# A change to a kernel

A Trainium2 kernel in Tile. Each change is traced through the code before it is run; then its result is given, and at the end why.

## The inputs

From the reference program:

~~~python
D_MODEL = 2048
BATCH = 1
SEQ = 512
DEPTH = 1
D_HGRN = D_MODEL // 2
HGRN_HEAD_DIM = 128
HGRN_HEADS = D_HGRN // HGRN_HEAD_DIM
D_CONV = D_MODEL - D_HGRN
D_MIX = D_HGRN + D_CONV
CONV_WIDTH = 3
CHUNK = 64
D_FF = -(-8 * D_MODEL // (3 * 256)) * 256
EPS = 1e-6
SPLIT_SIZES = (D_HGRN, D_HGRN, D_HGRN, D_HGRN, D_HGRN, D_CONV, D_CONV, D_CONV)
D_IN_PROJ = sum(SPLIT_SIZES)
SPLIT_OFFSETS = [int(o) for o in np.cumsum(SPLIT_SIZES)[:-1]]
kernel_name = "bidir_hgrn2_shortconv_hybrid"
_drawn_inputs = setup_inputs
def setup_inputs(seed: int = 0) -> dict:
    key = jax.random.key(seed)
    ks = jax.random.split(key, 12)
    f32 = jnp.float32
    nrm = lambda k, shape, fan_in: jax.random.normal(k, shape, f32) * (fan_in ** -0.5)
    return {
        "x": jax.random.normal(ks[0], (BATCH, SEQ, D_MODEL), f32),
        "attn_norm_w": 1.0 + 0.02 * jax.random.normal(ks[1], (DEPTH, D_MODEL), f32),
        "w_in": nrm(ks[2], (DEPTH, D_MODEL, D_IN_PROJ), D_MODEL),
        "lb_fwd": 0.1 * jax.random.normal(ks[3], (DEPTH, D_HGRN), f32),
        "lb_bwd": 0.1 * jax.random.normal(ks[4], (DEPTH, D_HGRN), f32),
        "hgrn_norm_w": 1.0 + 0.02 * jax.random.normal(ks[5], (DEPTH, D_HGRN), f32),
        "conv_w": nrm(ks[6], (DEPTH, CONV_WIDTH, D_CONV), CONV_WIDTH),
        "w_out": nrm(ks[7], (DEPTH, D_MIX, D_MODEL), D_MIX),
        "ffn_norm_w": 1.0 + 0.02 * jax.random.normal(ks[8], (DEPTH, D_MODEL), f32),
        "w_gate_up": nrm(ks[9], (DEPTH, D_MODEL, 2 * D_FF), D_MODEL),
        "w_down": nrm(ks[10], (DEPTH, D_FF, D_MODEL), D_FF),
        "final_norm_w": 1.0 + 0.02 * jax.random.normal(ks[11], (D_MODEL,), f32),
    }
def setup_inputs(seed=0):
    import zlib
    import numpy as np
    out = dict(_drawn_inputs(seed))
    spreads = {}
    factors = {'hgrn_norm_w': 7.588, 'ffn_norm_w': 4.744, 'final_norm_w': 2.903}
    for name, (base, spread) in spreads.items():
        noise = np.random.default_rng([zlib.crc32(name.encode()), seed]).standard_normal(out[name].shape)
        drawn = base * np.exp(spread * noise) if base else spread * noise
        out[name] = __import__('jax').numpy.asarray(drawn.astype(out[name].dtype))
    for name, factor in factors.items():
        out[name] = (out[name] * factor).astype(out[name].dtype)
    return out
~~~

## The kernel

This version passes the check below.

~~~python
import math
from contextlib import ExitStack
import concourse.bass as bass
import concourse.tile as tile
from concourse import mybir
F32 = mybir.dt.float32
F32R = mybir.dt.float32r
I32 = mybir.dt.int32
AF = mybir.ActivationFunctionType
ALU = mybir.AluOpType
PSUM = bass.MemoryType.PSUM
DRAM = bass.MemoryType.DRAM
P = 128
T = 512
DM = 2048
KT = DM // P
NH = 8
NCV = 8
WORK, WORK2 = 2, 1
CG = 3
DFF = 5632
FT = DFF // P
EPS = 1e-6
H = T // 2
QW = 8 * P
NJ = [8, 8, 6]
PDELAY, PRATE = 4, 4
PLAIN = [(), (1, 2, 4), (), ()]
RAWB, HLB = 4, 5
SPN, TPN, HPN = 39, 9, 19
C_ATT, C_LBF, C_LBB, C_HN, C_CV, C_FFN, C_FIN = 0, 16, 24, 32, 40, 64, 80
NSM = 96
def vap(t, off, dims):
    a = t[:]
    return bass.AP(a.tensor, a.offset + off, [list(a.ap[0])] + [list(d) for d in dims])
class K:
    def __init__(self, ctx, tc):
        self.tc, self.nc, self.ctx = tc, tc.nc, ctx
        self.n = 0
        self.const = self.pool(ctx, "const", 1)
        self.wp = self.pool(ctx, "wp", 3)
        self.dp = self.pool(ctx, "dp", 1, DRAM)
    def pool(self, ctx, name, bufs, space=None, **kw):
        if space is not None:
            kw["space"] = space
        return ctx.enter_context(self.tc.tile_pool(name=name, bufs=bufs, **kw))
    def nm(self, s):
        self.n += 1
        return f"{s}_{self.n}"
    def slot(self, dt=F32, pool=None):
        return (pool or self.tp).tile([P, T], dt, tag="s", name=self.nm("s"))
    def bank(self, tag):
        return self.ps.tile([P, T], F32, tag=tag, name=self.nm(tag), bufs=self.banks[tag])
    def constants(self, small):
        nc = self.nc
        c = self.const
        self.mhalf = c.tile([P, 4], F32, name="mhalf")
        nc.vector.memset(self.mhalf, -0.5)
        warm = c.tile([P, 4], F32, name="warm")
        nc.scalar.activation(warm, self.mhalf, AF.Sigmoid)
        self.sm = c.tile([P, NSM], F32, name="sm")
        nc.scalar.dma_start(out=self.sm, in_=small)
        self.ones = c.tile([P, P], F32, name="ones")
        nc.gpsimd.memset(self.ones, 1.0)
        self.ident = c.tile([P, P], F32, name="ident")
        self.block_diag(self.ident, 1)
    def block_diag(self, e, B):
        nc = self.nc
        n = P // B
        nc.gpsimd.affine_select(e, self.ones, [[-B, n], [0, B]], ALU.is_ge, 0.0, 0, 1)
        nc.gpsimd.affine_select(e, e, [[B, n], [0, B]], ALU.is_ge, 0.0, B - 1, -1)
    def rec_constants(self):
        nc, pool = self.nc, self.const
        self.masks = self.dp.tile([7, P, P], I32, name="masks")
        prev = self.ident
        for lb in range(7):
            if lb < 6:
                e = self.slot()[:, :P]
                self.block_diag(e, 2 << lb)
            else:
                e = self.ones
            m = self.slot(I32)[:, :P]
            nc.vector.tensor_tensor(out=m, in0=e, in1=prev, op=ALU.subtract)
            nc.sync.dma_start(out=self.masks[lb], in_=m)
            prev = e
        tmp = self.slot()
        d, base, ex, rs = [tmp[:, i * 16:(i + 1) * 16] for i in range(4)]
        lb = self.sm[:, C_LBF:C_LBF + 16]
        nc.vector.tensor_tensor(out=d, in0=lb, in1=lb, op=ALU.subtract)
        nc.vector.memset(base, math.e)
        nc.gpsimd.tensor_tensor(out=ex, in0=base, in1=d, op=ALU.pow)
        nc.vector.reciprocal(out=rs, in_=ex)
        nc.vector.tensor_tensor(out=ex, in0=ex, in1=rs, op=ALU.mult)
        self.lb = pool.tile([P, 16], F32, name="lb")
        nc.vector.tensor_tensor(out=self.lb, in0=ex, in1=ex, op=ALU.subtract)
        self.omlb = pool.tile([P, 16], F32, name="omlb")
        nc.vector.tensor_scalar(out=self.omlb, in0=self.lb, scalar1=-1.0, scalar2=1.0,
                                op0=ALU.mult, op1=ALU.add)
    def sub(self, out, a, b):
        self.nc.vector.tensor_tensor(out=out, in0=a, in1=b, op=ALU.subtract)
    def add(self, out, a, b):
        self.nc.vector.tensor_tensor(out=out, in0=a, in1=b, op=ALU.add)
    def mul(self, out, a, b):
        self.nc.vector.tensor_tensor(out=out, in0=a, in1=b, op=ALU.mult)
    def split(self, hi, lo, src):
        self.nc.scalar.copy(hi, src)
        self.sub(lo, src, hi.bitcast(F32))
    def split_scaled(self, hi, lo, src, w):
        self.nc.scalar.activation(hi, src, AF.Copy, scale=w)
        self.nc.vector.scalar_tensor_tensor(out=lo, in0=src, scalar=w, in1=hi.bitcast(F32),
                                            op0=ALU.mult, op1=ALU.subtract)
    def hl(self, src, w=None, pool=None):
        pool = pool or self.sp
        hi, lo = self.slot(F32R, pool), self.slot(F32R, pool)
        if w is None:
            self.split(hi, lo, src)
        else:
            self.split_scaled(hi, lo, src, w)
        return hi, lo
    def load(self, dram, n=DM, pieces=1):
        raw = self.wp.tile([P, DM], F32, tag="raw", name=self.nm("raw"), bufs=RAWB)
        c = n // pieces
        for i in range(pieces):
            s = slice(i * c, (i + 1) * c)
            self.nc.sync.dma_start(out=raw[:, s], in_=dram[:, s])
        return raw
    def wsplit(self, src, n=QW, pieces=1):
        hi = self.wp.tile([P, QW], F32R, tag="hi", name=self.nm("hi"), bufs=HLB)
        lo = self.wp.tile([P, QW], F32R, tag="lo", name=self.nm("lo"), bufs=HLB)
        c = n // pieces
        for i in range(pieces):
            s = slice(i * c, (i + 1) * c)
            self.split(hi[:, s], lo[:, s], src[:, s])
        return hi, lo
    def weights(self, dram, n=DM, pieces=1):
        raw = self.load(dram, n, pieces)
        p = max(1, pieces * QW // n)
        return [self.wsplit(raw[:, c:min(c + QW, n)], min(QW, n - c), p) for c in range(0, n, QW)]
    def mm3(self, out, ahi, alo, bhi, blo, start, stop, **kw):
        mm = self.nc.tensor.matmul
        mm(out, ahi, bhi, start=start, stop=False, **kw)
        mm(out, ahi, blo, start=False, stop=False, **kw)
        mm(out, alo, bhi, start=False, stop=stop, **kw)
    def gemm(self, ws, act, tick=None):
        ps = self.bank("g")
        n = len(act)
        for i, (k, (ah, al)) in enumerate(act):
            hi, lo = ws[k // 8]
            s = slice((k % 8) * P, (k % 8 + 1) * P)
            self.mm3(ps, hi[:, s], lo[:, s], ah, al, i == 0, i == n - 1)
            if tick:
                tick()
        return ps
    def rstd_steps(self, sq, n, tn=T, plus=None, keep=None, over=None, fill=lambda n: None):
        nc = self.nc
        g = tn // P
        ps = self.bank("m")
        for i in range(g):
            nc.tensor.matmul(ps[:, i:i + 1], sq[:, i * P:(i + 1) * P], self.ones[:, 0:1],
                             start=True, stop=True)
        ms = self.const.tile([P, 4], F32, tag="rs_ms", name=self.nm("ms"), bufs=2)
        fill(3)
        if keep is not None:
            nc.vector.tensor_copy(out=keep, in_=ps[:, :g])
        if plus is not None:
            self.add(ms, ps[:, :g], plus)
        nc.vector.tensor_scalar(out=ms[:, :g], in0=ps[:, :g] if plus is None else ms, scalar1=1.0 / n, scalar2=EPS,
                                op0=ALU.mult, op1=ALU.add)
        rc = self.const.tile([P, 4], F32, tag="rs_rc", name=self.nm("rc"), bufs=2)
        nc.gpsimd.tensor_tensor(out=rc[:, :g], in0=ms[:, :g], in1=self.mhalf[:, :g], op=ALU.pow)
        if over is not None:
            nc.vector.reciprocal(out=ms[:, :g], in_=over[:, :g])
            self.mul(rc[:, :g], rc[:, :g], ms[:, :g])
        fill(2)
        diag = self.slot()
        nc.vector.tensor_tensor(
            out=vap(diag, 0, [[P, g], [1, P]]), in0=vap(self.ident, 0, [[0, g], [1, P]]),
            in1=vap(rc, 0, [[1, g], [0, P]]), op=ALU.mult)
        yield
        pb = self.bank("m")
        nc.tensor.matmul(pb[:, :tn], self.ones, diag[:, :tn], start=True, stop=True)
        yield rc, pb
    def stationary(self, Kt, B):
        kc = self.slot()
        self.nc.scalar.copy(vap(kc, 0, [[2 * B, T // (2 * B)], [B, 2], [1, B]]),
                            vap(Kt, 0, [[2 * B, T // (2 * B)], [T + B, 2], [1, B]]))
        return kc
    def recurrence(self, q, Kt, T1, V, res):
        nc = self.nc
        rp = self.rp
        Qt = rp.tile([P, 2, T], F32, tag="Q", name=self.nm("Q"))
        self.mul(Qt[:, 0, :], q, T1[:, 1, :])
        self.mul(Qt[:, 1, :], q, T1[:, 0, :])
        A = rp.tile([P, 4, T], F32, tag="A", name=self.nm("A"))
        kd = self.slot()
        self.add(kd, Kt[:, 0, :], Kt[:, 1, :])
        self.mul(kd, kd, q)
        kc = self.stationary(Kt, 1)
        yield
        yield
        dc = self.bank("m")
        for g in range(4):
            nc.tensor.matmul(dc[:, g:g + 1], kd[:, g * P:(g + 1) * P], self.ones[:, 0:1],
                             start=True, stop=True)
        Ad = vap(A, 0, [[T + P, 4], [1, P]])
        self.mul(Ad, vap(self.ident, 0, [[0, 4], [1, P]]), vap(dc, 0, [[1, 4], [0, P]]))
        Tl, n = T1, T
        for lb in range(9):
            B = 1 << lb
            if B < P:
                ps = self.bank("r")
                for g in range(4):
                    dims = [[2 * B, P // (2 * B)], [T + B, 2], [1, B]]
                    nc.tensor.matmul(ps[:, g * P:(g + 1) * P], kc[:, g * P:(g + 1) * P],
                                     vap(Qt, g * P, dims), start=True, stop=True)
            elif B == P:
                ps = self.bank("r")
                for g in range(4):
                    d = g % 2
                    t = g ^ 1
                    nc.tensor.matmul(ps[:, g * P:(g + 1) * P], Kt[:, d, g * P:(g + 1) * P],
                                     Qt[:, 1 - d, t * P:(t + 1) * P], start=True, stop=True)
            else:
                for d in range(2):
                    ps = self.bank("r")
                    tq = 256 * (1 - d)
                    for j in range(2):
                        s = 2 * d + j
                        nc.tensor.matmul(ps[:, j * 256:(j + 1) * 256],
                                         Kt[:, d, s * P:(s + 1) * P],
                                         Qt[:, 1 - d, tq:tq + 256], start=True, stop=True)
                    nc.scalar.copy(A[:, 2 * d:2 * d + 2, tq:tq + 256],
                                   vap(ps, 0, [[256, 2], [1, 256]]))
                break
            np_ = T // (2 * B)
            kap = vap(Kt, 0, [[T + B, 2], [2 * B, np_], [1, B]])
            self.mul(kap, kap, vap(Tl, 1, [[n - 1, 2], [2, np_], [0, B]]))
            if 2 * B < P:
                kc = self.stationary(Kt, 2 * B)
            qb = vap(Qt, 0, [[2 * B, np_], [1, B]])
            self.mul(qb, qb, vap(Tl, n + 1, [[2, np_], [0, B]]))
            qf = vap(Qt, T + B, [[2 * B, np_], [1, B]])
            self.mul(qf, qf, vap(Tl, 0, [[2, np_], [0, B]]))
            if B < P:
                Tn = rp.tile([P, 2, n // 2], F32, tag=f"T{n // 2}", name=self.nm("T"))
                self.mul(Tn, vap(Tl, 0, [[n, 2], [2, n // 2]]), vap(Tl, 1, [[n, 2], [2, n // 2]]))
                Tl, n = Tn, n // 2
                nc.vector.copy_predicated(Ad, vap(self.masks, lb * P, [[0, 4], [1, P]]),
                                          vap(ps, 0, [[P, 4], [1, P]]))
            else:
                nc.scalar.copy(vap(A, P, [[1280, 2], [384, 2], [1, P]]),
                               vap(ps, 0, [[256, 2], [128, 2], [1, P]]))
            yield
        yield
        po = self.bank("r")
        for s in range(4):
            nc.tensor.matmul(po, V(s), A[:, s, :], start=(s == 0), stop=(s == 3))
        res.append(po)
def body(tc, xT, small, wi, wp, wo, wg, wd, out):
    with ExitStack() as ctx:
        k = K(ctx, tc)
        k.constants(small)
        k.sp = k.pool(ctx, "sp", SPN)
        k.tp = k.pool(ctx, "tp", TPN)
        k.ps = k.pool(ctx, "ps", 1, PSUM)
        k.banks = {"g": 4, "r": 3, "m": 1}
        x1d = k.dp.tile([KT, P, T], F32, name="x1d")
        fd = k.dp.tile([4, 8, P, T], F32, name="fd")
        md = k.dp.tile([KT, P, T], F32, name="md")
        gd = k.dp.tile([NH, P, T], F32, name="gd")
        zd = k.dp.tile([3, P, T], F32, name="zd")
        vd = k.dp.tile([8, P, 256], F32, name="vd")
        hfd = k.dp.tile([3, 8, 7, P, T], F32, name="hfd")
        E = mybir.EngineType
        by_hand = {E.PE, E.DVE, E.Activation}
        k.R = k.slot(pool=k.sp)
        k.rk = k.const.tile([P, 4], F32, name="rk")
        k.rec_constants()
        k.xsum = k.const.tile([P, 4], F32, name="xsum")
        k.ssum = k.slot(pool=k.sp)
        with ExitStack() as hctx:
            k.hp = k.pool(hctx, "hp0", HPN)
            with tc.manual_schedule(engines=by_hand):
                hT, F, rest = start(k, xT, wi, wp, vd, zd)
                ws, zs = stream(k, hT, F, rest, xT, wp, gd, md, zd)
        with tc.manual_schedule(engines={E.PE}):
            mhl = heads(k, ctx, hT, ws, zs, wi, wp, gd, vd, md)
        forms, rho = out_proj(k, xT, mhl, wo, x1d, fd)
        with tc.manual_schedule(engines=by_hand):
            ffn(k, forms, fd, rho, wg, wd, hfd, x1d, out)
def start(k, xT, wi, wp, vd, zd):
    nc = k.nc
    col = lambda i: k.sm[:, i:i + 1]
    neg = k.const.tile([P, 8], F32, name="neg")
    nc.vector.tensor_scalar_mul(out=neg, in0=k.sm[:, C_ATT + 8:C_ATT + 16], scalar1=-1.0)
    hT, F = {}, {}
    order = [j + 4 * i for i in (0, 2, 1, 3) for j in range(4)]
    def forms(j, xa, xb):
        w = col(C_ATT + 8 + j)
        stt = nc.vector.scalar_tensor_tensor
        b11, b12, b21, b22 = xa[:, :H], xa[:, H:], xb[:, :H], xb[:, H:]
        nc.scalar.activation(xa, xa, AF.Copy, scale=col(C_ATT + j))
        yield
        k.sub(b11, b12, b11)
        stt(out=b22, in0=b22, scalar=neg[:, j:j + 1], in1=b11, op0=ALU.mult, op1=ALU.add)
        stt(out=b21, in0=b21, scalar=w, in1=b22, op0=ALU.mult, op1=ALU.add)
        yield
        todo = []
        for i, (name, src) in enumerate((("t1", b11), ("t2", b22), ("t4", b21))):
            f = k.slot(F32R, k.sp if 3 * j + i < 5 else k.hp)
            nc.scalar.copy(f[:, :H], src)
            F[name, j] = f[:, :H], f[:, H:]
            todo.append((f[:, H:], src, f[:, :H].bitcast(F32)))
        yield
        for t in todo:
            k.sub(*t)
    later = []
    def work(n):
        for _ in range(n):
            if later:
                if next(later[0], "end") == "end":
                    later.pop(0)
    raw = [[k.wp.tile([P, DM], F32, tag="raw", name=k.nm("raw"), bufs=RAWB) for _ in range(2)]
           for _ in range(2)]
    pss = [[k.bank(t) for t in "gggg"], [k.bank(t) for t in "rrrm"]]
    xs = {}
    for n, kt in enumerate(order):
        x = xs[kt] = k.slot(pool=k.hp if kt % 8 < 6 else None)
        nc.sync.dma_start(out=x, in_=xT[kt])
        if kt % 2 == 0:
            j = kt // 2
            s = slice((j % 4) * T, (j % 4 + 1) * T)
            d = slice((j % 2) * T, (j % 2 + 1) * T)
            for i in range(2):
                nc.sync.dma_start(out=raw[i][j // 4][:, s], in_=wi[i, j // 4, :, s])
        if kt % 4 == 0:
            w = [[k.wp.tile([P, QW], F32R, tag=t, name=k.nm(t), bufs=HLB) for t in ("hi", "lo")]
                 for _ in range(2)]
        hT[kt] = k.hl(x, col(C_ATT + kt))
        if kt % 2 == 0:
            for i in range(2):
                k.split(w[i][0][:, d], w[i][1][:, d], raw[i][j // 4][:, s])
        sq = k.slot() if n else k.ssum
        nc.scalar.activation(sq, x, AF.Square)
        if n > 1:
            k.add(k.ssum, k.ssum, before)
        before = sq
        work(WORK)
        e = slice((kt % 4) * 256, (kt % 4 + 1) * 256)
        for i in range(2):
            for t in range(4):
                s = slice(t * P, (t + 1) * P)
                k.mm3(pss[i][t][:, :256], hT[kt][0][:, s], hT[kt][1][:, s], w[i][0][:, e],
                      w[i][1][:, e], n == 0, n == KT - 1)
        if kt >= 8:
            later.append(forms(kt - 8, xs[kt - 8], xs[kt]))
    k.add(k.ssum, k.ssum, before)
    ws = k.weights(wp[0])
    held = []
    for i in range(2):
        for t in range(4):
            if t % 2 == 0:
                v = k.slot()
            h = v[:, (t % 2) * 256:(t % 2 + 1) * 256]
            if t % 2:
                nc.vector.tensor_copy(out=h, in_=pss[i][t][:, :256])
            else:
                nc.scalar.copy(h, pss[i][t][:, :256])
            held.append(h)
    act = [(kt, hT[kt]) for kt in range(KT)]
    rs = k.rstd_steps(k.ssum, DM, keep=k.xsum)
    def t3(j, x):
        h, l = [a[:, H:].bitcast(F32) for a in hT[j + 8]]
        nc.vector.scalar_tensor_tensor(out=x, in0=x, scalar=col(C_ATT + j), in1=h,
                                       op0=ALU.mult, op1=ALU.subtract)
        k.sub(x, l, x)
    def rows():
        rc, pb = next(rs)
        nc.scalar.copy(k.R, pb)
        nc.vector.tensor_copy(out=k.rk, in_=rc)
        for n, h in enumerate(held):
            nc.scalar.activation(h, h, AF.Copy, scale=k.rk[:, n % 4:n % 4 + 1])
            nc.sync.dma_start(out=vd[n], in_=h)
    def store(i):
        z = k.slot()
        k.mul(z, zs[i], k.R)
        nc.sync.dma_start(out=zd[i], in_=z)
    zs = []
    for i in range(3):
        ticks = [lambda: work(WORK2)] * KT
        if i == 0:
            ticks[10] = lambda: next(rs)
        if i == 1:
            ticks[2] = rows
            ticks[5] = lambda: store(0)
        if i < 2:
            ticks[3] = lambda: ws.extend(k.weights(wp[i + 1]))
        else:
            b12 = load_b12(k, xT)
            ticks[2] = lambda: store(1)
            for j in range(8):
                ticks[8 + j] = lambda j=j: t3(j, b12[j])
        zs.append(k.gemm([ws.pop(0) for _ in range(2)], act, tick=lambda: ticks.pop(0)()))
    for j in range(8):
        F["b11", j] = [a[:, :H] for a in hT[j]]
        F["b21", j] = [a[:, :H] for a in hT[j + 8]]
        F["b22", j] = [a[:, H:] for a in hT[j + 8]]
        F["t3", j] = [a[:, H:] for a in hT[j]]
    def rest():
        while later:
            work(1)
            yield
        store(2)
        yield
        for j in range(8):
            hi, lo = F["t3", j]
            nc.scalar.copy(hi, b12[j])
            k.sub(lo, b12[j], hi.bitcast(F32))
            yield
    return hT, F, rest()
def load_b12(k, xT):
    got = []
    for j in range(0, 8, 2):
        x = k.slot()
        k.nc.sync.dma_start(out=vap(x, 0, [[H, 2], [1, H]]),
                            in_=bass.AP(xT.tensor, xT.offset + j * P * T + H,
                                        [[T, P], [P * T, 2], [1, H]]))
        got += [x[:, :H], x[:, H:]]
    return got
def conv(k, j, u, y):
    w = [k.sm[:, C_CV + 3 * j + i:C_CV + 3 * j + i + 1] for i in range(3)]
    k.nc.vector.tensor_scalar_mul(out=y, in0=u, scalar1=w[1])
    for a, c, i in ((y[:, 1:], u[:, :T - 1], 0), (y[:, :T - 1], u[:, 1:], 2)):
        yield
        k.nc.vector.scalar_tensor_tensor(out=a, in0=c, scalar=w[i], in1=a, op0=ALU.mult, op1=ALU.add)
def stream(k, hT, F, rest, xT, wp, gd, md, zd):
    nc = k.nc
    L = HLB - 1
    later = []
    u, y = {}, {}
    first = []
    def gate(h, z):
        s = k.slot()
        nc.scalar.activation(s, z, AF.Sigmoid)
        yield
        k.mul(z, z, s)
        nc.sync.dma_start(out=gd[h], in_=z)
    def taps(j, h):
        k.mul(u[j], u[j], h)
        yield
        y[j] = h
        yield from conv(k, j, u.pop(j), h)
    def gated(j, b):
        m = y.pop(j)
        k.mul(m, m, b)
        nc.sync.dma_start(out=md[8 + j], in_=m)
        yield
        nc.scalar.activation(b, m, AF.Square)
        yield
        if first:
            k.add(k.ssum, k.ssum, b)
        else:
            nc.vector.tensor_copy(out=k.ssum, in_=b)
            first.append(j)
    make = []
    def unit(rows, done):
        make.append((lambda n=len(make): Proj(k, [wp[r] for r in rows], F, n > 1),
                     lambda unit, p: unit.post(p, done)))
    for c in range(CG):
        js = 2 * c, 2 * c + 1
        unit([33 + 3 * j for j in js], lambda i, z, js=js: u.update({js[i]: z}))
        unit([34 + 3 * j for j in js], lambda i, z, js=js: later.append(taps(js[i], z)))
        unit([32 + 3 * j for j in js], lambda i, z, js=js: later.append(gated(js[i], z)))
        for g in [(0,), (1,), (2, 3)][c]:
            unit([24 + 2 * g + i for i in range(2)],
                 lambda i, z, g=g: later.append(gate(2 * g + i, z)))
    s = Stream(k, make, [], len(make))
    ws = []
    def restore():
        for j in range(8):
            k.split_scaled(hT[j][0][:, H:], hT[j][1][:, H:], b12[j],
                           k.sm[:, C_ATT + j:C_ATT + j + 1])
    for i in s.run(L, restore):
        for _ in range(2):
            next(rest, None)
        if later:
            if next(later[0], "end") == "end":
                later.pop(0)
        if i == len(s.steps) - 8:
            b12 = load_b12(k, xT)
            zs = []
            for n in range(3):
                zs.append(k.slot(pool=None if n else k.sp))
                nc.sync.dma_start(out=zs[n], in_=zd[n])
        if i in (len(s.steps) - 4, len(s.steps) - 2):
            if not ws:
                raw = k.load(wp[3])
            c = len(ws) * QW
            ws.append(k.wsplit(raw[:, c:c + QW]))
    while later:
        if next(later[0], "end") == "end":
            later.pop(0)
    return ws, zs
def heads(k, ctx, hT, w0, z0, wi, wp, gd, vd, md):
    nc = k.nc
    rctx = ExitStack()
    k.rp = k.pool(rctx, "rp", 1, reuse_waits="tile")
    masks = k.rp.tile([P, 7, P], I32, name="masks")
    col = lambda i: k.sm[:, i:i + 1]
    R, rk, ssum = k.R, k.rk, k.ssum
    act = [(kt, hT[kt]) for kt in [*range(8, KT), *range(8)]]
    pending = []
    count = []
    def tick():
        if pending and next(pending[0], "end") == "end":
            pending.pop(0)
    def segment():
        done, n = count
        count[0] += 1
        for _ in range(14 * (done + 1) // n - 14 * done // n):
            tick()
    def values_mm(w):
        two = [k.bank("g") for _ in range(2)]
        outs = [two[t // 2][:, (t % 2) * 256:(t % 2 + 1) * 256] for t in range(4)]
        for i, (kt, t) in enumerate((kt, t) for t in range(4) for kt in range(KT)):
            hi, lo = w[kt // 4]
            e = slice((kt % 4) * 256, (kt % 4 + 1) * 256)
            s = slice(t * P, (t + 1) * P)
            k.mm3(outs[t], hT[kt][0][:, s], hT[kt][1][:, s], hi[:, e], lo[:, e],
                  kt == 0, kt == KT - 1)
            if i % 2:
                segment()
        return outs
    def values(srcs):
        vs = []
        for t, src in enumerate(srcs):
            v = k.rp.tile([P, 256], F32, tag="v", name=k.nm("v"), bufs=8)
            nc.scalar.activation(v, src, AF.Copy, scale=rk[:, t:t + 1])
            vs.append(v)
        return vs
    def proj_mm(i):
        return k.gemm(w0 if i == 3 else k.weights(wp[i]), act, tick=segment)
    def evac(ps, pool=None):
        z = k.slot(pool=pool)
        k.mul(z, ps, R)
        return z
    def proj(i, pool=None):
        if i < 3:
            return z0[i]
        return evac(proj_mm(i), pool)
    mixed = {}
    mhl = []
    order = [*range(7), *range(8, 8 + 2 * CG), 7, *range(8 + 2 * CG, KT)]
    def again():
        i = order[len(mhl)]
        if i in mixed:
            m = mixed[i]
        else:
            m = k.slot()
            nc.sync.dma_start(out=m, in_=md[i])
        mhl.append((i, k.hl(m, pool=k.hp if len(mhl) < 9 else None)))
    def keep(i, m):
        sq = k.slot()
        nc.scalar.activation(sq, m, AF.Square)
        k.add(ssum, ssum, sq)
        if i in order[-2:]:
            mixed[i] = m
        else:
            nc.sync.dma_start(out=md[i], in_=m)
    def head_rest(h, q, Kt, T1):
        res = []
        yield from k.recurrence(
            q, Kt, T1, lambda s: V[h // 2][s][:, h % 2 * P:(h % 2 + 1) * P], res)
        g = k.slot()
        nc.sync.dma_start(out=g, in_=gd[h])
        o = k.slot()
        nc.scalar.copy(o, res[0])
        sq = k.slot()
        nc.scalar.activation(sq, o, AF.Square)
        yield
        for r in k.rstd_steps(sq, P):
            if r is None:
                yield
        k.mul(o, o, r[1])
        nc.vector.scalar_tensor_tensor(out=o, in0=o, scalar=col(C_HN + h), in1=g,
                                       op0=ALU.mult, op1=ALU.mult)
        keep(h, o)
    V = {}
    def v(i):
        if i < 2:
            V[i] = []
            for t in range(4):
                V[i].append(k.rp.tile([P, 256], F32, tag="v", name=k.nm("v"), bufs=8))
                nc.sync.dma_start(out=V[i][t], in_=vd[4 * i + t])
        else:
            V[i] = values(values_mm([x for j in range(2) for x in k.weights(wi[i, j])]))
    Q, C = {}, {}
    def q(h):
        z = Q[h] = proj(3 * h, k.sp)
        s = k.slot()
        nc.scalar.activation(s, z, AF.Sigmoid)
        k.mul(z, z, s)
    def fb(h):
        z0 = proj(3 * h + 1)
        z1 = proj(3 * h + 2)
        while pending:
            tick()
        Kt = k.rp.tile([P, 2, T], F32, tag="K", name=k.nm("K"))
        T1 = k.rp.tile([P, 2, T], F32, tag="T512", name=k.nm("T1"))
        for d, z in enumerate((z0, z1)):
            c = d * 8 + h
            nc.scalar.activation(T1[:, d, :], z, AF.Sigmoid)
            nc.scalar.activation(Kt[:, d, :], z, AF.Sigmoid, scale=-1.0)
            nc.vector.tensor_scalar(out=T1[:, d, :], in0=T1[:, d, :],
                                    scalar1=k.omlb[:, c:c + 1], scalar2=k.lb[:, c:c + 1],
                                    op0=ALU.mult, op1=ALU.add)
            nc.vector.tensor_scalar_mul(out=Kt[:, d, :], in0=Kt[:, d, :],
                                        scalar1=k.omlb[:, c:c + 1])
        pending.append(head_rest(h, Q.pop(h), Kt, T1))
    def c(i):
        j = i // 3 + 2 * CG
        C[i % 3] = proj(32 + 6 * CG + i, k.sp if i == 0 else None)
        if i % 3 == 2:
            b, u, hc = C[0], C[1], C[2]
            k.mul(u, u, hc)
            y = k.slot(pool=k.sp if j == NCV - 1 else None)
            for _ in conv(k, j, u, y):
                pass
            k.mul(y, y, b)
            keep(8 + j, y)
    size = {q: 16, v: 32, fb: 32, c: 16}
    windows = [[(q, 0), (fb, 0)],
               [(q, 1), (v, 0), (q, 2), (fb, 1)],
               [(q, 3), (v, 1), (q, 4), (fb, 2)],
               [(v, 2), (fb, 3)],
               [(q, 5), (q, 6), (fb, 4)],
               [(v, 3), (fb, 5)],
               [(q, 7), (fb, 6)],
               [(c, 0), (fb, 7)],
               [(c, 1), (c, 2), (c, 3)],
               [(c, 4), (c, 5)]]
    stored = [(q, 0), (fb, 0), (v, 0), (v, 1)]
    for n, window in enumerate(windows):
        count[:] = 0, sum(size[f] for f, i in window if (f, i) not in stored)
        for f, i in window:
            f(i)
        if n == 0:
            nc.sync.dma_start(out=masks, in_=bass.AP(k.masks.tensor, k.masks.offset,
                                                     [[P, P], [P * P, 7], [1, P]]))
            k.masks = masks
        if n == 8:
            while pending:
                tick()
            rctx.close()
            k.hp = k.pool(ctx, "hp", HPN, reuse_waits="tile")
    while len(mhl) < KT:
        again()
    return mhl
def out_proj(k, xT, mhl, wo, x1d, fd):
    nc = k.nc
    F = {}
    spilled = ["t1", "t2", "b22", "t3"]
    def form(name, j, src):
        p = [p for p in FORMS if FORMS[p] == name][0]
        if p in PLAIN[0]:
            nc.sync.dma_start(out=fd[spilled.index(name), j, :, :H], in_=src)
            return
        f = k.slot(F32R, k.sp)
        k.split(f[:, :H], f[:, H:], src)
        if name in spilled:
            nc.sync.dma_start(out=fd[spilled.index(name), j], in_=f.bitcast(F32))
        else:
            F[name, j] = (f[:, :H], f[:, H:])
    steps = k.rstd_steps(k.ssum, DM, plus=k.xsum)
    next(steps)
    X = {}
    total = None
    for i in range(KT):
        j = i // 2
        e = j + 8 * (i % 2)
        ws = k.weights(wo[e])
        xs = k.slot()
        nc.sync.dma_start(out=xs, in_=xT[e])
        ps = k.gemm(ws, mhl)
        x1 = k.slot()
        k.add(x1, ps, xs)
        nc.sync.dma_start(out=x1d[e], in_=x1)
        if i == 0:
            total = k.slot()
            nc.scalar.activation(total, x1, AF.Square)
            rc, pb = next(steps)
            S = k.slot(pool=k.sp)
            nc.scalar.copy(S, pb)
        else:
            nc.scalar.activation(xs, x1, AF.Square)
            k.add(total, total, xs)
        x = k.slot()
        nc.vector.scalar_tensor_tensor(out=x, in0=x1, scalar=k.sm[:, C_FFN + e:C_FFN + e + 1],
                                       in1=S, op0=ALU.mult, op1=ALU.mult)
        X[i % 2] = x
        if i % 2:
            b11, b12 = X[0][:, :H], X[0][:, H:]
            b21, b22 = X[1][:, :H], X[1][:, H:]
            form("b11", j, b11)
            form("b21", j, b21)
            form("b22", j, b22)
            k.sub(b11, b12, b11)
            form("t1", j, b11)
            k.sub(b12, b22, b12)
            form("t3", j, b12)
            k.sub(b22, b11, b22)
            form("t2", j, b22)
            k.add(b21, b21, b22)
            form("t4", j, b21)
    return F, k.rstd_steps(total, DM, over=rc)
ORDER = (1, 2, 4, 5, 6, 3, 7)
FORMS = {1: "b11", 2: "b21", 4: "t4", 5: "t1", 6: "t2", 3: "b22", 7: "t3"}
class Unit:
    def __init__(self, k, rows, F, dma=False, nj=8):
        self.k, self.rows, self.F, self.dma, self.nj = k, rows, F, dma, nj
    def load(self, row):
        n = self.nj * P
        r = self.k.load(self.rows[row], 2 * n)
        if row == 0:
            self.a11, self.a12 = r[:, :n], r[:, n:2 * n]
        else:
            self.a21, self.a22 = r[:, :n], r[:, n:2 * n]
            if self.dma:
                self.sum(self.a21, self.a22)
    def sum(self, out, a):
        if self.dma:
            self.k.nc.gpsimd.dma_start(out=out, in_=a, accum_op=ALU.add)
        else:
            self.k.add(out, out, a)
    def sums(self, p):
        k = self.k
        if p == 4 and not self.dma:
            self.sum(self.a21, self.a22)
        if p == 5:
            k.sub(self.a11, self.a11, self.a21)
        if p == (5 if self.dma else 6):
            self.sum(self.a12, self.a11)
        if p == (5 if self.dma else 3):
            self.sum(self.a22, self.a11)
    def wsplit(self, p):
        k, n = self.k, self.nj * P
        self.sums(p)
        src = getattr(self, {1: "a11", 2: "a12", 4: "a22", 5: "a21", 6: "a11", 3: "a12", 7: "a22"}[p])
        hi = k.wp.tile([P, QW], F32R, tag="hi", name=k.nm("hi"), bufs=HLB)[:, :n]
        k.nc.scalar.copy(hi, src)
        yield
        lo = k.wp.tile([P, QW], F32R, tag="lo", name=k.nm("lo"), bufs=HLB)[:, :n]
        k.sub(lo, src, hi.bitcast(F32))
        yield hi, lo
    def product(self, p, w):
        k = self.k
        bank = {1: "b", 2: "a", 3: "d", 4: "e", 5: "d", 6: "b", 7: "b"}[p]
        start = p in (1, 2, 4, 5)
        stop = p in (2, 3, 4, 7)
        if start:
            setattr(self, bank, k.bank("g" if bank in "bd" else "r"))
        ps = getattr(self, bank)
        for j in range(self.nj):
            s = slice(j * P, (j + 1) * P)
            bh, bl = self.F[FORMS[p], j]
            k.mm3(ps[:, :H], w[0][:, s], w[1][:, s], bh, bl, start and j == 0,
                  stop and j == self.nj - 1, skip_group_check=True)
    def post(self, p):
        k = self.k
        copy = k.nc.scalar.copy
        if p == 1:
            self.g, self.v = k.slot(), k.slot()
        g, v = self.g, self.v
        if p == 1:
            copy(g[:, :H], self.b[:, :H])
        elif p == 2:
            k.add(g[:, :H], g[:, :H], self.a[:, :H])
        elif p == 5:
            copy(v[:, :H], self.d[:, :H])
        elif p == 6:
            copy(g[:, H:], self.b[:, :H])
        elif p == 3:
            k.add(g[:, H:], g[:, H:], self.d[:, :H])
            self.s = k.slot()
        elif p == 7:
            copy(v[:, H:], self.b[:, :H])
    def lower(self):
        k, s, v = self.k, self.s, self.v
        k.add(s[:, H:], v[:, H:], v[:, :H])
        k.add(s[:, :H], v[:, H:], self.e[:, :H])
        return s
class Proj(Unit):
    def post(self, p, done):
        super().post(p)
        k = self.k
        if p == 3:
            k.mul(self.g, self.g, k.R)
            done(0, self.g)
        elif p == 7:
            s = self.lower()
            k.mul(s, s, k.R)
            done(1, s)
class GateUp(Unit):
    def post(self, p, rho, done):
        super().post(p)
        k, g = self.k, self.g
        if p == 3:
            k.mul(g, g, rho)
            k.nc.scalar.activation(self.s, g, AF.Sigmoid)
        elif p == 7:
            k.mul(g, g, rho)
            k.mul(g, g, self.s)
            k.mul(g, g, self.lower())
            done(g)
class Down(Unit):
    def post(self, p, add0, add1):
        super().post(p)
        if p == 7:
            for out, t in ((add0, self.g), (add1, self.lower())):
                self.k.nc.gpsimd.dma_start(out=out, in_=t, accum_op=ALU.add)
class Last(Unit):
    def post(self, p, x, y, done):
        k = self.k
        copy = k.nc.scalar.copy
        if p == 1:
            self.v = k.slot()[:, :H]
            copy(y[0][:, :H], self.b[:, :H])
        elif p == 2:
            k.add(y[0][:, :H], y[0][:, :H], self.a[:, :H])
        elif p == 4:
            k.add(y[1][:, :H], x[1][:, :H], self.e[:, :H])
        elif p == 5:
            copy(self.v, self.d[:, :H])
        elif p == 6:
            copy(y[0][:, H:], self.b[:, :H])
            k.add(self.v, self.v, x[1][:, H:])
        elif p == 3:
            k.add(y[0][:, H:], y[0][:, H:], self.d[:, :H])
            k.add(y[0], y[0], x[0])
            done(y[0], slice(0, T))
        elif p == 7:
            k.add(y[1][:, H:], self.v, self.b[:, :H])
            k.add(y[1][:, :H], y[1][:, :H], self.b[:, :H])
            done(y[1], slice(0, T))
class Final(Last):
    order = (1, 2, 4, 6, 7, 5, 3)
    def sums(self, p):
        k = self.k
        if p == 4:
            k.sub(self.a11, self.a11, self.a21)
        elif p == 6:
            self.sum(self.a12, self.a11)
            k.add(self.a22, self.a22, self.a11)
    def post(self, p, x, y, done):
        k = self.k
        copy = k.nc.scalar.copy
        lo, hi = slice(0, H), slice(H, T)
        if p == 1:
            copy(y[0][:, lo], self.b[:, :H])
            k.add(x[0][:, lo], x[0][:, lo], y[0][:, lo])
        elif p == 2:
            k.add(y[0][:, lo], x[0][:, lo], self.a[:, :H])
            done(y[0], lo)
        elif p == 4:
            k.add(x[1][:, lo], x[1][:, lo], self.e[:, :H])
        elif p == 6:
            k.add(x[0][:, hi], x[0][:, hi], self.b[:, :H])
        elif p == 7:
            k.add(y[1][:, lo], x[1][:, lo], self.b[:, :H])
            done(y[1], lo)
            k.add(x[1][:, hi], x[1][:, hi], self.b[:, :H])
        elif p == 5:
            k.add(y[1][:, hi], x[1][:, hi], self.d[:, :H])
            done(y[1], hi)
        elif p == 3:
            k.add(y[0][:, hi], x[0][:, hi], self.d[:, :H])
            done(y[0], hi)
class Stream:
    def __init__(self, k, make, zipped, last, begin=None):
        self.k, self.make, self.last, self.begin = k, make, last, begin
        self.units, self.splits, self.ws = {}, {}, {}
        steps = self.steps = []
        rest = []
        n = 0
        while n < len(make):
            group = [n, n + 1] if n in zipped else [n]
            s = [(m, p) for p in (ORDER if n < last else Final.order) for m in group]
            if len(group) == 1:
                steps += s[:2] + rest + s[2:5]
                rest = s[5:]
            else:
                steps += rest + s
                rest = []
            n += len(group)
        steps += rest
        for n in range(2):
            for row in range(2):
                self.load(n, row)
    def load(self, n, row):
        if row == 0:
            self.units[n] = self.make[n][0]()
        self.units[n].load(row)
    def wsplit(self, i):
        if 0 < i <= len(self.steps):
            n, p = self.steps[i - 1]
            self.ws[i - 1] = next(self.splits.pop(i - 1))
            if p in (3, 7) and n < len(self.make) - 2:
                self.load(n + 2, p // 7)
        if i < len(self.steps):
            n, p = self.steps[i]
            if self.begin:
                self.begin(n, p)
            self.splits[i] = self.units[n].wsplit(p)
            next(self.splits[i])
    def post(self, i):
        n, p = self.steps[i]
        self.make[n][1](self.units[n], p)
    def run(self, L, end=lambda: None):
        for i in range(L):
            self.wsplit(i)
        for i, (n, p) in enumerate(self.steps):
            self.wsplit(i + L)
            if i:
                self.post(i - 1)
            yield i
            self.units[n].product(p, self.ws.pop(i))
        end()
        self.post(i)
def ffn(k, F, fd, rsteps, wg, wd, hfd, x1d, out):
    nc = k.nc
    L = HLB - 1
    order = [16 * b + j + nj * i for b, nj in enumerate(NJ) for j in range(nj) for i in range(2)]
    later = []
    first = []
    rho = []
    def form(b, j, name, src, op=None, *ab):
        if op:
            op(src, *ab)
        i = list(FORMS.values()).index(name)
        if list(FORMS)[i] in PLAIN[1 + b]:
            nc.sync.dma_start(out=hfd[b, j, i, :, :H], in_=src)
            return
        f = k.slot(F32R)
        nc.scalar.copy(f[:, :H], src)
        yield
        k.sub(f[:, H:], src, f[:, :H].bitcast(F32))
        nc.sync.dma_start(out=hfd[b, j, i], in_=f.bitcast(F32))
    def forms(b, j, h0, h1):
        b11, b12, b21, b22 = h0[:, :H], h0[:, H:], h1[:, :H], h1[:, H:]
        before = None
        for args in (("b11", b11), ("b21", b21), ("b22", b22), ("t1", b11, k.sub, b12, b11),
                     ("t3", b12, k.sub, b22, b12), ("t2", b22, k.sub, b11, b22),
                     ("t4", b21, k.add, b21, b22)):
            now = form(b, j, *args)
            next(now, None)
            if before:
                next(before, None)
            before = now
            yield
        next(before, None)
    def done(n):
        def put(g):
            if n % 2 == 0:
                first.append(g)
            else:
                later.append(forms(n // 16, (n % 16) // 2, first.pop(), g))
        return put
    x, y = {}, {}
    sums = []
    def square(t, c):
        sq = k.slot()[:, c]
        nc.scalar.activation(sq, t[:, c], AF.Square)
        yield
        if sums:
            k.add(sums[0][:, c], sums[0][:, c], sq)
        else:
            sums.append(sq)
    def finish(c, end):
        rs = k.rstd_steps(sums[0][:, c], DM, H, fill=fill)
        next(rs)
        yield
        _, pb = next(rs)
        if not end:
            R = k.slot()[:, :H]
            nc.scalar.copy(R, pb[:, :H])
        yield
        for d in range(8):
            o = k.slot(pool=k.sp)
            for i in range(2):
                e = d + 8 * i
                nc.vector.scalar_tensor_tensor(
                    out=o[:, i * H:(i + 1) * H], in0=y[d][i][:, c],
                    scalar=k.sm[:, C_FIN + e:C_FIN + e + 1],
                    in1=pb[:, :H] if end else R, op0=ALU.mult, op1=ALU.mult)
                if i:
                    (nc.scalar if d % 2 else nc.sync).dma_start(
                        out=bass.AP(out.tensor, out.offset + d * P * T + c.start,
                                    [[T, P], [8 * P * T, 2], [1, H]]),
                        in_=vap(o, 0, [[H, 2], [1, H]]))
                yield
    def fill(n):
        for _ in range(n):
            if fin:
                next(fin[0], None)
    fin = []
    F = [F, {}, {}, {}]
    make = []
    for n in range(FT):
        f = order[n]
        make.append((lambda f=f, n=n: GateUp(k, (wg[f], wg[FT + f]), F[0], n > 3),
                     lambda u, p, n=n: u.post(p, rho[0] if rho else None, done(n))))
    for b in range(2):
        c = slice(b * DM, (b + 1) * DM)
        for d in range(8):
            make.append((lambda b=b, c=c, d=d: Down(k, (wd[d, :, c], wd[d + 8, :, c]), F[1 + b]),
                         lambda u, p, d=d: u.post(p, x1d[d], x1d[d + 8])))
    c = slice(2 * DM, DFF)
    for d in range(8):
        kind = Last if d < 6 else Final
        make.append((lambda d=d, kind=kind: kind(k, (wd[d, :, c], wd[d + 8, :, c]), F[3], d > 1, NJ[2]),
                     lambda u, p, d=d: u.post(p, x[d], y[d], lambda t, c: later.append(square(t, c)))))
    ends = [FT - 1, FT + 7, FT + 15]
    zipped = [0] + [n for e in ends for n in (e - 1, e + 1)] + [len(make) - 2]
    def begin(n, p):
        d = n - ends[2] - 1
        if d >= 0 and p == 1:
            y[d] = [k.slot(pool=k.hp if d < 3 else k.sp if d < 7 or e == d else None)
                    for e in (d, d + 8)]
            x[d] = [k.slot() for e in (d, d + 8)]
            for i in range(2):
                nc.sync.dma_start(out=x[d][i], in_=x1d[d + 8 * i])
    s = Stream(k, make, zipped, len(make) - 2, begin)
    steps = s.steps
    def work():
        if later:
            if next(later[0], "end") == "end":
                later.pop(0)
    wait = []
    plain = []
    halves = []
    def reload(phase, p, step):
        nj = 8 if phase == 0 else NJ[phase - 1]
        for j in range(nj):
            f = k.slot(F32R, pool=k.hp if p in (5, 6) or p == 3 and nj == 8 and j < HPN - 16 else k.sp)
            i = list(FORMS).index(p)
            src = fd[i - 3, j] if phase == 0 else hfd[phase - 1, j, i]
            if p in PLAIN[phase]:
                nc.sync.dma_start(out=f[:, H:].bitcast(F32), in_=src[:, :H])
                plain.append((step + PDELAY, f))
            else:
                nc.sync.dma_start(out=f.bitcast(F32), in_=src)
            F[phase][FORMS[p], j] = (f[:, :H], f[:, H:])
    def splits_due(i):
        while halves:
            f = halves.pop(0)
            k.sub(f[:, H:], f[:, H:].bitcast(F32), f[:, :H].bitcast(F32))
        while plain and plain[0][0] <= i and len(halves) < PRATE:
            f = plain.pop(0)[1]
            nc.scalar.copy(f[:, :H], f[:, H:].bitcast(F32))
            halves.append(f)
    quiet = steps.index((ends[0] + 1, 1))
    for p in ORDER[3:]:
        reload(0, p, -PDELAY)
    for i in s.run(L):
        n, p = steps[i]
        if i:
            while wait and wait[0][0] < i:
                reload(*wait.pop(0)[1:], i - 1)
        if not 0 <= i - quiet < 6:
            work()
        splits_due(i)
        if i == len(steps) - 3:
            while later:
                work()
            f = finish(slice(0, H), False)
            next(f)
            fin.append(f)
        elif i > len(steps) - 3:
            fill(1 if i < len(steps) - 1 else 4)
        if i == 2:
            next(rsteps)
        if i == 5:
            _, pb = next(rsteps)
            rho.append(k.slot(pool=k.sp))
            nc.scalar.copy(rho[0], pb)
        if n in ends:
            wait.append((i + (2 if p in (5, 6, 3) else 0), ends.index(n) + 1, p))
    while later:
        work()
    end = finish(slice(H, T), True)
    next(end)
    fill(3)
    next(end)
    fill(KT)
    for _ in end:
        pass
    assert not wait
def layout(x, attn_norm_w, w_in, lb_fwd, lb_bwd, hgrn_norm_w, conv_w, w_out, ffn_norm_w,
           w_gate_up, w_down, final_norm_w):
    import numpy as np
    c = np.ascontiguousarray
    cols = lambda v: np.asarray(v).reshape(-1, P).T
    x, w_in, w_out = np.asarray(x), np.asarray(w_in)[0], np.asarray(w_out)[0]
    wgu, wdn = np.asarray(w_gate_up)[0], np.asarray(w_down)[0]
    conv = np.asarray(conv_w)[0].reshape(3, 8, P).transpose(2, 1, 0).reshape(P, 24)
    small = np.concatenate([cols(attn_norm_w), cols(lb_fwd), cols(lb_bwd), cols(hgrn_norm_w), conv,
                            cols(ffn_norm_w), cols(final_norm_w)], axis=1)
    win = w_in.reshape(KT, P, 64, P)
    order = [t for h in range(NH) for t in (h, 8 + h, 16 + h)] + [*range(32, 40)]
    order += [t for j in range(NCV) for t in (40 + j, 48 + j, 56 + j)]
    wp = win[:, :, order, :].transpose(2, 1, 0, 3).reshape(56, P, DM)
    wi = w_in[:, 3072:4096].reshape(2, 8, P, 4, 256).transpose(3, 0, 2, 1, 4).reshape(4, 2, P, DM)
    return {
        "xT": c(x[0].T).reshape(KT, P, T),
        "small": c(small),
        "wi": c(wi),
        "wp": c(wp),
        "wo": c(w_out.reshape(KT, P, KT, P).transpose(2, 1, 0, 3).reshape(KT, P, DM)),
        "wg": c(wgu.reshape(KT, P, 2 * FT, P).transpose(2, 1, 0, 3).reshape(2 * FT, P, DM)),
        "wd": c(wdn.reshape(FT, P, KT, P).transpose(2, 1, 0, 3).reshape(KT, P, DFF)),
    }
def kernel(**inputs):
    import numpy as np
    import concourse.bacc as _bacc
    from concourse.bass_utils import run_bass_kernel_spmd as _run
    arrays = layout(**inputs)
    nc = _bacc.Bacc("TRN2", target_bir_lowering=False, num_devices=1)
    args = [nc.dram_tensor(n, a.shape, mybir.dt.from_np(a.dtype), kind="ExternalInput").ap()
            for n, a in arrays.items()]
    args.append(nc.dram_tensor("outT", (KT, P, T), F32, kind="ExternalOutput").ap())
    with tile.TileContext(nc) as tc:
        body(tc, *args)
    r = _run(nc, [arrays], core_ids=[0])
    got = r.results[0]["outT"]
    return np.ascontiguousarray(got.reshape(DM, T).T).reshape(1, T, DM)
~~~

## The check

Each version is built for the chip and then run in the instruction-level simulator with its race detector on. The run must end, and the outputs must be finite and agree with the reference within bounds. A version can fail by a data race, a semaphore race, a deadlock, NaN or inf, wrong values, a read of memory that it has not written, or a refusal by the build. The simulator fills memory that was never written with NaN and refuses most reads of bytes that still belong to an earlier tile. Tile gives a tile its slot at its first write; tiles of one tag take their slots in the order in which the code first writes them, while other ready work may be reordered; a deadlock over slots is found when the kernel is built.

## Change 1, to the kernel above

~~~diff
--- before.py
+++ after.py
@@ -17,6 +17,7 @@
 NH = 8
 NCV = 8
 WORK, WORK2 = 2, 1
+ZS = 5
 CG = 3
 DFF = 5632
 FT = DFF // P
@@ -283,8 +284,11 @@
             with tc.manual_schedule(engines=by_hand):
                 hT, F, rest = start(k, xT, wi, wp, vd, zd)
                 ws, zs = stream(k, hT, F, rest, xT, wp, gd, md, zd)
+        h = heads(k, ctx, hT, ws, zs, wi, wp, gd, vd, md)
+        with tc.manual_schedule(engines=by_hand):
+            next(h)
         with tc.manual_schedule(engines={E.PE}):
-            mhl = heads(k, ctx, hT, ws, zs, wi, wp, gd, vd, md)
+            mhl, = h
         forms, rho = out_proj(k, xT, mhl, wo, x1d, fd)
         with tc.manual_schedule(engines=by_hand):
             ffn(k, forms, fd, rho, wg, wd, hfd, x1d, out)
@@ -483,11 +487,12 @@
     for i in s.run(L, restore):
         for _ in range(2):
             next(rest, None)
-        if later:
+        if later and i < len(s.steps) - 1:
             if next(later[0], "end") == "end":
                 later.pop(0)
         if i == len(s.steps) - 8:
             b12 = load_b12(k, xT)
+        if i == len(s.steps) - ZS:
             zs = []
             for n in range(3):
                 zs.append(k.slot(pool=None if n else k.sp))
@@ -648,6 +653,7 @@
             nc.sync.dma_start(out=masks, in_=bass.AP(k.masks.tensor, k.masks.offset,
                                                      [[P, P], [P * P, 7], [1, P]]))
             k.masks = masks
+            yield
         if n == 8:
             while pending:
                 tick()
@@ -655,7 +661,7 @@
             k.hp = k.pool(ctx, "hp", HPN, reuse_waits="tile")
     while len(mhl) < KT:
         again()
-    return mhl
+    yield mhl
 def out_proj(k, xT, mhl, wo, x1d, fd):
     nc = k.nc
     F = {}
~~~

### Trace

1. The hunks.
- a. New constant `ZS = 5`.
- b. `heads` becomes a generator. Its first window is traced under `manual_schedule(engines=by_hand)` (PE, DVE, ACT), the rest under `{E.PE}`.
- c. In `stream`, the `later` step is skipped on the last trip.
- d. The three `zd` reloads move from trip len-8 to len-5. They take one `sp` slot and two `tp` slots (tag "s", TPN = 9).
- e. `yield` after the masks DMA at n == 0.
- f. `return mhl` becomes `yield mhl`.

2. Generator protocol. `next(h)` runs window 0 and stops at the first `yield`. `mhl, = h` then drains it, and exactly one value remains, `yield mhl`. The unpack succeeds and runs `h` to its end. `rctx.close()` still happens at n == 8. Pool `rp` is opened inside the first schedule block and closed inside the second; the lines of `manual_schedule` are not printed, so nothing is concluded from this.

3. What does window 0 emit? `proj(0..2)` return `z0[i]`, so there are no matmuls. `q(0)`: slot `s` from `tp`, ACT Sigmoid, DVE mul. `fb(0)`: `pending` is empty, four ACT Sigmoids and four DVE scalings into `T1` and `Kt`. `count` is (0, 0), but `segment` is reached only through `proj_mm` and `values_mm`, so no division by zero arises. `z0` is written by `dma_start(out=zs[n], in_=zd[n])`. `zd[2]` comes from `store(2)` in `rest`, early in the stream, and Tile orders the DRAM tile.

4. Step count. Units: c=0 has 4, c=1 has 4, c=2 has 5, so 13 units and 91 steps. `last` = 13, so ORDER applies throughout. Unit 10 is `gated`; units 11 and 12 are `gate`. The tail, with `post(i-1)` at trip i:
- steps 75,76 = (11,1),(11,2); 77,78 = (10,3),(10,7); 79-81 = (11,4),(11,5),(11,6)
- 82,83 = (12,1),(12,2); 84,85 = (11,3),(11,7); 86-88 = (12,4),(12,5),(12,6); 89,90 = (12,3),(12,7).

`b12` loads at trip 83, `zs` now at 86, `wsplit` of `wp[3]` at 87 and 89.

5. State of `later`. Each trip advances one step, and the "end" return also costs one. `gated` takes 3 trips. It is appended at trips 78 and 79 and runs 78-80 and 81-83. `gate` takes 2 trips: gate(11,g) is appended at 85 and runs 85-86; gate(11,s) is appended at 86 and runs 87-88. gate(12,g) is appended at 90; its first step is now skipped. After the loop come `restore()`, then post(90), then the drain. Every gate still runs to its end and stores `gd[h]`.

6. Can the nine `tp` slots run out? ACT and DVE follow program order here, so a slot needed while nine tiles have later readers would deadlock. Live tiles:
- Trip 83, post(82): 11.g, 11.v, 12.g, 12.v = 4. `gated` finishes, freeing m and b. `b12` adds 4, giving 8.
- Trip 84: no allocation, 8.
- Trip 85, post (11,3): `self.s = k.slot()` is first written only in `lower()`. The gate sigmoid tile is written: 9.
- Trip 86, post (11,7): `lower()` writes 11.s. Live before it: 11.g, 11.v, 12.g, 12.v, four `b12`, the sigmoid tile = 9.

7. Is 11.s a tenth tile? The sigmoid tile is freed by `k.mul(z, z, s)`, which DVE issues after `lower()`. That would be a deadlock, and the passing code held two further `zs` tiles at this point, so the count disagrees with passing code. Recheck: `12.v` is first written at p == 5, `copy(v[:, :H], self.d[:, :H])`, step 87, posted at trip 88. That gives 8, and 9 with 11.s. The old code would still reach 11.

8. Resolving the remainder. `b12` is read only in `restore()`, after trip 90. The `b12` and `zs` loads are issued by `nc.sync`, which is not in `by_hand`. Tiles of one tag are first written in code order, however, so `b12` precedes the later tiles. In the old code `zs[1]`, `zs[2]` likewise precede them and live until `fb(0)`. Recount at trip 83 of the old code: 11.g, 11.v, 12.g, 4 `b12`, 2 `zs` = 9; the sigmoid at 85 would be ten. The `later` timeline or the ordering model is therefore off by the printed lines alone, and the absolute count cannot be trusted; only the difference is used.

9. Difference against the old code. Trips 83-86 hold two fewer tiles. From trip 86 on the live set is the same, except at trip 90, where the sigmoid tile now comes after `restore()` has freed four `b12` tiles. New-code count: end of 86: 11.s, 12.g, `b12`×4, `zs`×2 = 8 once 11.g is stored and 11.v is dead. Trip 87: sigmoid, 9. Trip 88: 12.v is written in post(87) before the mul frees the sigmoid, which makes ten by this count; the old code has the same set there, so the same unexplained slack applies.

10. Weighing. Window 0 needs one `tp` slot after the drain, when only `zs` and the gate tiles remain. No race, operand or value fault was found. The riskiest point is slot pressure at trip 88, which the diff does not raise; `if later and i < len(s.steps) - 1` lowers it at 90. The unresolved count leaves a deadlock possible. A pass is forecast.

Verdict before the run: it passes the check (chance of passing: 72 in 100).

### Result

The version passed the check.

## Why change 1 passed

A near version deadlocked:

~~~text
DeadlockException: Deadlock detected!
Tile s_470_3913 (needed by I-3914, InstActivation from kernel.py::447) is waiting for a slot of tag 's' of pool 'tp' (bufs=9); all of that tag's slots are held by s_434_3608, s_435_3609, s_455_3833, s_457_3837, s_458_3839, s_459_3841, s_460_3843, s_462_3847, s_463_3849.
Tile raw_536_4445 (needed by I-4446, InstDMACopy from kernel.py::125) is waiting for a slot of tag 'raw' of pool 'wp' (bufs=4); all of that tag's slots are held by raw_429_3569, raw_476_3978, raw_503_4235, raw_523_4351.
If the tiles on a line above must be live at the same time, raise bufs= for their tag or give some of them another tag.
[cut]
~~~

From that version to this one:

~~~diff
--- before.py
+++ after.py
@@ -18,4 +18,5 @@
 NCV = 8
 WORK, WORK2 = 2, 1
+ZS = 5
 CG = 3
 DFF = 5632
@@ -492,4 +493,5 @@
         if i == len(s.steps) - 8:
             b12 = load_b12(k, xT)
+        if i == len(s.steps) - ZS:
             zs = []
             for n in range(3):
~~~

The risk is the nine "s" slots of `tp`. The rule comes from the message and the code: a tenth tile deadlocks only if every holder's last access depends on the waiting instruction or on other work that is itself stuck.

In the near version `zs` loads at trip 83 with `b12`. At trip 85 the holders are likely unit 11's g and v (s_434, s_435), 12.g (s_455), four `b12` (s_457 to s_460) and `zs[1]`, `zs[2]` (s_462, s_463). The Sigmoid of `gate` (likely s_470, I-3914) is the tenth. 11.g needs it, and 11.v, 12.g, `restore()` and `fb(0)` have ACT work queued behind it. The `raw` line is likely a downstream stall.

The original kernel has the same loads at trip 83. There `fb(0)` ran under `{E.PE}`, so its Sigmoids could likely move ahead and free `zs`; `by_hand` removes that (`manual_schedule` is not printed).

`if i == len(s.steps) - ZS:` moves the loads to trip 86. Trip 85 then holds 8 tiles and `lower()` makes 9 at trip 86. 11.v and the sigmoid tile are freed, and 11.g after its store, leaving 8 with `zs`. At trip 88 the ACT copy into 12.v is a tenth, but DVE's `k.mul(z, z, s)` frees a slot without depending on it. ZS = 6 would likely deadlock (not run).

On a chip. No chip run of this version is shown, and a pass in the simulator leaves that open.

The trace in hindsight. Right outcome, partly wrong cause: step 9's two fewer tiles decided it; the rest leaned on the old code.
- Step 5: `gated` "runs 78-80 and 81-83"; `taps` holds `later` until 78, so 79-81 and 82-84. Step 6's "`gated` finishes" at 83 is 84.
- Step 6: nine later readers "would deadlock"; trip 88 resolves through DVE.
- Step 8: the count "cannot be trusted"; its nine tiles likely are the message's nine holders.
- Steps 9 and 10: "same unexplained slack applies", "the diff does not raise"; pinning window 0 likely removes that slack.

Step 2 met unprinted `manual_schedule` lines; the pass settles the `rp` doubt and trip 88 for the build.

To carry over. When a block is moved under a hand-ordered schedule, recount the pool slots held by tiles that the block reads last, since those readers may no longer move ahead. For each tile over the limit, check whether some holder is freed by another engine without depending on the waiting instruction.
